# Softmax normalisation for the prompt tiles of prompt_band moved from the gate path to the probabilities on GpSimd, with the semaphore waits and instruction order that follow from it

A Trainium2 kernel in raw Bass, reviewed for correctness before it was run.

## The reference

~~~python
import jax, jax.numpy as jnp
from jax import lax
import numpy as np
D_MODEL = 1024
BATCH = 1
SEQ = 2048
DEPTH = 2
DEC_BATCH = 8
DEC_SEQ = 16
PAST_LEN = 128
CHUNK = 64
N_PAST_CHUNKS = 8
PAST_BAND = N_PAST_CHUNKS * CHUNK
BAND = (N_PAST_CHUNKS + 1) * CHUNK
MIX_WIDTH = 3 * D_MODEL // 4
X_WIDTH = D_MODEL // 4
D_INNER = MIX_WIDTH + X_WIDTH
HD_A = 64
H_A = MIX_WIDTH // HD_A
REL_CLIP = 128
DK_B = 128
DV_B = 128
H_B = MIX_WIDTH // DK_B
H_X = 4
HD_X = X_WIDTH // H_X
N_MEM = 256
N_MIXERS = 2
N_A = (DEPTH + 1) // 2
N_B = DEPTH // 2
D_PROJ = 3 * MIX_WIDTH + X_WIDTH + D_INNER
EPS = 1e-6
NEG = -1e30
F32 = jnp.float32
kernel_name = 'hybrid_streaming_encoder_step'
def rmsnorm(x, g):
    x32 = x.astype(F32)
    y = x32 * lax.rsqrt(jnp.mean(x32 * x32, axis=-1, keepdims=True) + EPS)
    return (y * g.astype(F32)).astype(x.dtype)
def heads(t, h, d):
    return t.reshape(*t.shape[:-1], h, d)
def rel_bias_lookup(table, dist):
    idx = jnp.clip(dist, -REL_CLIP, REL_CLIP) + REL_CLIP
    return table[:, idx].astype(F32)
def band_attn_prompt(q, k, v, table):
    b, t = q.shape[:2]
    nc = t // CHUNK
    qc = q.reshape(b, nc, CHUNK, H_A, HD_A)
    pad = ((0, 0), (N_PAST_CHUNKS, 0), (0, 0), (0, 0), (0, 0))
    kp = jnp.pad(k.reshape(b, nc, CHUNK, H_A, HD_A), pad)
    vp = jnp.pad(v.reshape(b, nc, CHUNK, H_A, HD_A), pad)
    kb = jnp.concatenate([kp[:, j:j + nc] for j in range(N_PAST_CHUNKS + 1)], axis=2)
    vb = jnp.concatenate([vp[:, j:j + nc] for j in range(N_PAST_CHUNKS + 1)], axis=2)
    s = jnp.einsum('bcqhd,bckhd->bchqk', qc, kb).astype(F32) * (HD_A ** -0.5)
    dist = PAST_BAND + jnp.arange(CHUNK)[:, None] - jnp.arange(BAND)[None, :]
    s = s + rel_bias_lookup(table, dist)
    valid = (jnp.arange(BAND) // CHUNK)[None, :] >= (N_PAST_CHUNKS - jnp.arange(nc))[:, None]
    s = jnp.where(valid[None, :, None, None, :], s, NEG)
    p = jax.nn.softmax(s, axis=-1).astype(v.dtype)
    o = jnp.einsum('bchqk,bckhd->bcqhd', p, vb)
    return o.reshape(b, t, MIX_WIDTH)
def band_attn_sample(q, k, v, k_cache, v_cache, table):
    b, s_len = q.shape[:2]
    L = k_cache.shape[1]
    kk = jnp.concatenate([k_cache.astype(k.dtype), k], axis=1)
    vv = jnp.concatenate([v_cache.astype(v.dtype), v], axis=1)
    s = jnp.einsum('bqhd,bkhd->bhqk', q, kk).astype(F32) * (HD_A ** -0.5)
    dist = L + jnp.arange(s_len)[:, None] - jnp.arange(L + s_len)[None, :]
    s = s + rel_bias_lookup(table, dist)
    p = jax.nn.softmax(s, axis=-1).astype(v.dtype)
    o = jnp.einsum('bhqk,bkhd->bqhd', p, vv)
    return o.reshape(b, s_len, MIX_WIDTH)
def hgrn2_inputs(a, b, c, lb):
    q = heads(a, H_B, DK_B).astype(F32)
    z = heads(b, H_B, DK_B).astype(F32)
    i = heads(c, H_B, DV_B).astype(F32)
    lbh = lb.reshape(H_B, DK_B)
    log_f = jnp.logaddexp(jnp.log(lbh), jnp.log1p(-lbh) + jax.nn.log_sigmoid(z))
    k = (1.0 - lbh) * jax.nn.sigmoid(-z)
    return q, k, i, log_f
def hgrn2_block(S, q, k, i, log_f):
    t = q.shape[1]
    A = jnp.cumsum(log_f, axis=1)
    causal = jnp.tril(jnp.ones((t, t), dtype=bool))
    diff = A[:, :, None] - A[:, None, :]
    decay = jnp.exp(jnp.where(causal[None, :, :, None, None], diff, -jnp.inf))
    attn = jnp.einsum('bthk,btshk,bshk->bhts', q, decay, k)
    o = jnp.einsum('bhts,bshv->bthv', attn, i) + jnp.einsum('bthk,bhkv->bthv', q * jnp.exp(A), S)
    a_last = A[:, -1]
    S_new = jnp.exp(a_last)[..., None] * S + jnp.einsum('bshk,bshv->bhkv', k * jnp.exp(a_last[:, None] - A), i)
    return S_new, o
def hgrn2_prompt(q, k, i, log_f):
    b, t = q.shape[:2]
    nb = t // CHUNK
    def to_blocks(u):
        return u.reshape(b, nb, CHUNK, *u.shape[2:]).swapaxes(0, 1)
    S0 = jnp.zeros((b, H_B, DK_B, DV_B), F32)
    S, o = lax.scan(lambda S, xs: hgrn2_block(S, *xs), S0,
                    (to_blocks(q), to_blocks(k), to_blocks(i), to_blocks(log_f)))
    return S, o.swapaxes(0, 1).reshape(b, t, H_B, DV_B)
def hgrn2_out(o, g, dtype):
    o = rmsnorm(o, g.reshape(H_B, DV_B))
    return o.reshape(*o.shape[:-2], MIX_WIDTH).astype(dtype)
def mem_kv(mem, g, w):
    kv = rmsnorm(mem, g) @ w
    return heads(kv[..., :X_WIDTH], H_X, HD_X), heads(kv[..., X_WIDTH:], H_X, HD_X)
def cross_attn(q, mk, mv):
    s = jnp.einsum('bthd,bmhd->bhtm', q, mk.astype(q.dtype)).astype(F32) * (HD_X ** -0.5)
    p = jax.nn.softmax(s, axis=-1).astype(q.dtype)
    o = jnp.einsum('bhtm,bmhd->bthd', p, mv.astype(q.dtype))
    return o.reshape(*o.shape[:-2], X_WIDTH)
def in_proj(x, g, w):
    p = rmsnorm(x, g) @ w
    m = MIX_WIDTH
    return (p[..., :m], p[..., m:2 * m], p[..., 2 * m:3 * m],
            heads(p[..., 3 * m:3 * m + X_WIDTH], H_X, HD_X), p[..., 3 * m + X_WIDTH:])
def out_proj(x, mix_o, xq, mk, mv, gate, w):
    y = jnp.concatenate([mix_o, cross_attn(xq, mk, mv)], axis=-1) * jax.nn.silu(gate)
    return x + y @ w
def setup_inputs(seed: int = 0) -> dict:
    key = jax.random.key(seed)
    ks = jax.random.split(key, 18)
    band_len = min(PAST_BAND, PAST_LEN)
    def nrm(k, shape, s=1.0):
        return s * jax.random.normal(k, shape, F32)
    return {
        'x_prompt': nrm(ks[0], (BATCH, SEQ, D_MODEL)),
        'x_sample': nrm(ks[1], (DEC_BATCH, DEC_SEQ, D_MODEL)),
        'cache_a_k': nrm(ks[2], (N_A, DEC_BATCH, band_len, H_A, HD_A)),
        'cache_a_v': nrm(ks[3], (N_A, DEC_BATCH, band_len, H_A, HD_A)),
        'state_b': nrm(ks[4], (N_B, DEC_BATCH, H_B, DK_B, DV_B), 0.3),
        'cache_mem_k': nrm(ks[5], (DEPTH, DEC_BATCH, N_MEM, H_X, HD_X)),
        'cache_mem_v': nrm(ks[6], (DEPTH, DEC_BATCH, N_MEM, H_X, HD_X)),
        'mem_prompt': nrm(ks[7], (BATCH, N_MEM, D_MODEL)),
        'ln_g': 1.0 + nrm(ks[8], (DEPTH, D_MODEL), 0.02),
        'w_in': nrm(ks[9], (DEPTH, D_MODEL, D_PROJ), D_MODEL ** -0.5),
        'w_out': nrm(ks[10], (DEPTH, D_INNER, D_MODEL), D_INNER ** -0.5),
        'rel_bias_table': nrm(ks[11], (N_A, H_A, 2 * REL_CLIP + 1), 0.5),
        'lower_bounds': nrm(ks[12], (N_B, MIX_WIDTH)),
        'hgrn_norm_g': 1.0 + nrm(ks[13], (N_B, MIX_WIDTH), 0.02),
        'mem_norm_g': 1.0 + nrm(ks[14], (DEPTH, D_MODEL), 0.02),
        'w_mem_kv': nrm(ks[15], (DEPTH, D_MODEL, 2 * X_WIDTH), D_MODEL ** -0.5),
        'final_g': 1.0 + nrm(ks[16], (D_MODEL,), 0.02),
    }
def reference(x_prompt, x_sample, cache_a_k, cache_a_v, state_b, cache_mem_k, cache_mem_v, mem_prompt,
              ln_g, w_in, w_out, rel_bias_table, lower_bounds, hgrn_norm_g, mem_norm_g, w_mem_kv, final_g):
    lb_all = jnp.cumsum(jax.nn.softmax(lower_bounds.astype(F32), axis=0), axis=0)
    lb_all = lb_all - lb_all[:1]
    xp, xs = x_prompt, x_sample
    ak_p, av_p, sb_p, mk_pl, mv_pl, ak_s, av_s, sb_s = [], [], [], [], [], [], [], []
    for l in range(DEPTH):
        j = l // N_MIXERS
        mk_p, mv_p = mem_kv(mem_prompt, mem_norm_g[l], w_mem_kv[l])
        a_p, b_p, c_p, xq_p, g_p = in_proj(xp, ln_g[l], w_in[l])
        a_s, b_s, c_s, xq_s, g_s = in_proj(xs, ln_g[l], w_in[l])
        if l % N_MIXERS == 0:
            k_p, v_p = heads(b_p, H_A, HD_A), heads(c_p, H_A, HD_A)
            o_p = band_attn_prompt(heads(a_p, H_A, HD_A), k_p, v_p, rel_bias_table[j])
            k_s, v_s = heads(b_s, H_A, HD_A), heads(c_s, H_A, HD_A)
            o_s = band_attn_sample(heads(a_s, H_A, HD_A), k_s, v_s, cache_a_k[j], cache_a_v[j], rel_bias_table[j])
            keep = min(PAST_BAND, k_p.shape[1])
            ak_p.append(k_p[:, -keep:])
            av_p.append(v_p[:, -keep:])
            ak_s.append(k_s)
            av_s.append(v_s)
        else:
            S_p, o = hgrn2_prompt(*hgrn2_inputs(a_p, b_p, c_p, lb_all[j]))
            o_p = hgrn2_out(o, hgrn_norm_g[j], xp.dtype)
            S_s, o = hgrn2_block(state_b[j].astype(F32), *hgrn2_inputs(a_s, b_s, c_s, lb_all[j]))
            o_s = hgrn2_out(o, hgrn_norm_g[j], xs.dtype)
            sb_p.append(S_p.astype(xp.dtype))
            sb_s.append(S_s.astype(state_b.dtype))
        xp = out_proj(xp, o_p, xq_p, mk_p, mv_p, g_p, w_out[l])
        xs = out_proj(xs, o_s, xq_s, cache_mem_k[l], cache_mem_v[l], g_s, w_out[l])
        mk_pl.append(mk_p)
        mv_pl.append(mv_p)
    y_prompt = rmsnorm(xp, final_g)
    y_sample = rmsnorm(xs, final_g)
    return (y_prompt, y_sample, jnp.stack(ak_p), jnp.stack(av_p), jnp.stack(sb_p), jnp.stack(mk_pl), jnp.stack(mv_pl),
            jnp.stack(ak_s), jnp.stack(av_s), jnp.stack(sb_s))
_drawn_inputs = setup_inputs
def setup_inputs(seed=0):
    import zlib
    import numpy as np
    out = dict(_drawn_inputs(seed))
    spreads = {}
    factors = {'hgrn_norm_g': 6.024, 'mem_norm_g': 2.773, 'final_g': 2.858}
    for name, (base, spread) in spreads.items():
        noise = np.random.default_rng([zlib.crc32(name.encode()), seed]).standard_normal(out[name].shape)
        drawn = base * np.exp(spread * noise) if base else spread * noise
        out[name] = __import__('jax').numpy.asarray(drawn.astype(out[name].dtype))
    for name, factor in factors.items():
        out[name] = (out[name] * factor).astype(out[name].dtype)
    return out
~~~

## The kernel before

This version passed the check below.

Parts that the change does not touch are left out, as marked.

~~~python
from contextlib import ExitStack
import concourse.bass as bass
from concourse import mybir
F32 = mybir.dt.float32
F32R = mybir.dt.float32r
U32 = mybir.dt.uint32
ALU = mybir.AluOpType
ACT = mybir.ActivationFunctionType
AX_X = mybir.AxisListType.X
P = 128
D = 1024
KD = D // P
SEQ = 2048
NT = SEQ // P
TS = NT
NTOK = SEQ + P
SB, SL = 8, 16
MIX = 768
MG = MIX // P
HA, HD = 12, 64
HX = 4
NMEM = 256
XW = HX * HD
NG = (3 * MIX + XW + D) // P
CHUNK = 64
BAND = 640
CLIP = 128
EPS = 1e-6
DEPTH = 2
BIG = 1e30
GQ, GK, GV, GX, GG = 0, MG, 2 * MG, 3 * MG, 3 * MG + 2
HALF, SHALF = 2 * P, P // 2
PASSES, TERMS, WPAIRS = NT // 4, 7, NG // 2
STEPS = TERMS * WPAIRS
ORDER = [0, 1, 2] + list(range(GG // 2, NG // 2)) + list(range(3, GG // 2))
# ... lines 36 to 50 left out
BLOCKS = [(0, 512), (512, 512), (1024, 384), (1408, 384), (1792, 384)]
NBLK = len(BLOCKS)
# ... lines 53 to 70 left out
class Semaphores:
# ... lines 72 to 75 left out
    def __call__(self, name):
        self.held.append(self.ctx.enter_context(self.nc.semaphore(name)))
        return self.held[-1]
    def software(self, name):
        return self._software.enter_context(self.nc.semaphore(name))
# ... lines 81 to 112 left out
class Early:
    COUNT, TILES = 5, [TS, 0, 1, 2, 3]
# ... lines 115 to 144 left out
class Opening:
    RING = 5
    SWIDE = 2 * P + P
# ... lines 148 to 196 left out
class Sample:
    STEPS = 4
# ... lines 199 to 245 left out
class Halves:
    SLOTS = TERMS + 2
    SUMS = {0: ((0, 0), (1, 1), ALU.add), 2: ((1, 0), (0, 0), ALU.subtract), 4: ((0, 1), (1, 1), ALU.subtract),
            5: ((0, 0), (0, 1), ALU.add), 6: ((1, 0), (1, 1), ALU.add)}
    PLAIN = {1: (0, 0), 3: (1, 1)}
# ... lines 251 to 278 left out
    MADE = {0: {0: 1, 2: 2, 4: 3, 5: 4, 6: 5}, 1: {0: 1, 6: 2, 2: 3, 5: 4, 4: 5}}
# ... lines 280 to 295 left out
class Terms:
    SUMS = {0: ((0, 0), (1, 1), ALU.add), 1: ((1, 0), (1, 1), ALU.add), 3: ((0, 0), (0, 1), ALU.add),
            5: ((1, 0), (0, 0), ALU.subtract), 6: ((0, 1), (1, 1), ALU.subtract)}
    PLAIN = {2: (1, 1), 4: (0, 0)}
    ON_DVE, ON_POOL = (0, 1, 3), (5, 6)
# ... lines 301 to 385 left out
class Room:
    WIDE = 2 * (HALF + SHALF)
# ... lines 388 to 402 left out
def hybrid_encoder(nc, x_prompt, x_sample, cache_a_k, cache_a_v, state_b, cache_mem_k, cache_mem_v, mem_prompt,
# ... lines 404 to 407 left out
    with top, nc.allow_non_contiguous_dma(reason="channel vectors onto partitions, and the small bias table"):
        def dram(name, shape):
            return nc.dram_tensor(name, shape, F32, kind="Internal").ap()
        def sb_in(ctx):
            return lambda name, shape, dt=F32: ctx.enter_context(nc.sbuf_tensor(name, shape, dt))
        def sb_far_in(ctx):
            return lambda name, shape, dt=F32: ctx.enter_context(nc.sbuf_tensor(name, shape, dt, side="right"))
        def ps_in(ctx):
            return lambda name, shape, dt=F32: ctx.enter_context(nc.psum_tensor(name, shape, dt))
# ... lines 417 to 510 left out
def begin(nc, sem, sb_in, ps_in, v, x, w, x_of, keep):
# ... lines 512 to 514 left out
    RING, PIECES, PER = 5, 8, 2
    order = ["m0", "m1", TS, 0, 1, 2, 3]
    S_ALL = len(order)
    s_in = [sem(f"bg_in{i}") for i in range(S_ALL)]
    HELD = [0, 1, 2, 3, 0, 1, 0, 1]
# ... lines 520 to 531 left out
    LAST = S_ALL - 1
# ... lines 533 to 538 left out
    with ExitStack() as ctx:
# ... lines 540 to 548 left out
        TP = [[ps(f"bg_tp{i}{h}", [P, 512]) for h in range(2)] for i in range(2)]
        KV = [ps(f"bg_kv{i}", [P, 512]) for i in range(4)]
# ... lines 551 to 778 left out
def project(nc, l, sem, ps_in, v, x, w, x_of, proj, keep, room, early, samp, opening):
    ident, g_ln, neg_half = v["ident"], v["g_ln"], v["neg_half"]
    ALL, TILES = PASSES * STEPS, 4 * (PASSES - 1)
# ... lines 782 to 788 left out
    TURNS = [(0, 0), (1, 0), (2, 0), (0, 1), (3, 1), (4, 1), (3, 0), (4, 0), (1, 1), (2, 1)]
    ON_ACT = [(2, 0), (4, 1), (4, 0), (2, 1)]
    LOWS = {5: 1, 6: 3, 8: 0, 10: 2, 12: 4, 13: 5, 14: 6}
    if l:
        x.evacuated = 8
    RAWS, TURNED = x.evacuated, len(TURNS) * l
# ... lines 795 to 802 left out
    COUNT = {plain: 0, gate: 1, forget: 2}
# ... lines 804 to 815 left out
    NOUT, LATER = (3, 13) if l else (2, 11)
    def stored(q):
        return 16 * sum(1 + 2 * (i < WPAIRS) for i in range(q % NOUT, q + 1, NOUT))
    with ExitStack() as ctx:
# ... lines 820 to 834 left out
        TP = ps(f"pj{l}_tp", [P, 512])
        SPACE = [B76[:, 0], B76[:, 1], B1[:], B52[:, 1], B4[:], B52[:, 0], TP[:], B3[:]]
        BANK = [B1[:], B52[:, 1], B4[:], B52[:, 0], B3[:], B76[:, 1], B76[:, 0]]
# ... lines 838 to 1247 left out
class Next:
    MASKED, BLK = 6, P // 4
    ROWS, LATE_ROWS = (0, 1, 2, 3, 6, 7, 4, 5), (6, 7)
# ... lines 1251 to 1269 left out
    def load_gate(self, sp, proj, t):
        sp.dma_start(self.gate[:, 0:3], self.cols(proj, GG, 3, t)).then_inc(self.s_ldg, 16)
        sp.dma_start(self.gate[:, 4:7], self.cols(proj, GG + 3, 3, t)).then_inc(self.s_ldg, 16)
        sp.dma_start(self.gate[:, 3:KD:4], self.cols(proj, GG + MG, 2, t)).then_inc(self.s_ldg, 16)
def sample_mix(nc, sem, sb_in, sb_far_in, ps_in, v, o_s, woh, wol, wor, samp, ahead):
    ident, proj, seqmask, neg_half = v["ident"], v["proj"], v["seqmask"], v["neg_half"]
    l, LEVELS, QUADS, QR, H3 = 1, 5, 4, 32, MG // 2
    ROWS, PLAIN_ROWS = Next.ROWS, (4, 5)
# ... lines 1278 to 1287 left out
    with ExitStack() as ctx:
# ... lines 1289 to 1311 left out
        XA = ps("sm_X", [P, 4 * 512])
        X = [XA[:, 512 * i:512 * (i + 1)] for i in range(4)]
        TP = [ps(f"sm_TP{i}", [P, 512]) for i in range(2)]
        OB = ps("sm_OB", [P, 1024])
# ... lines 1316 to 1325 left out
        with nc.Block() as block:
# ... lines 1327 to 1348 left out
            def _(pool):
# ... lines 1350 to 1379 left out
                pool.wait_ge(s_ms, 1)
                nc.gpsimd.tensor_tensor(rs[:], ms[:], neg_half[:, 0:MG], ALU.pow).then_inc(s_rs, 1)
            def masked(i):
                return 3 + 3 * i
            @block.tensor
            def _(pe):
# ... lines 1386 to 1429 left out
                def turn(u):
                    pe.wait_ge(s_exp, u + 1)
                    if u >= 2:
                        pe.wait_ge(s_xp, u - 1)
# ... lines 1434 to 1459 left out
                def sums(h):
                    hs = slice(h * P, (h + 1) * P)
                    pe.wait_ge(s_kz, h + 1)
                    if h == 0:
                        pe.wait_ge(s_exp, HX)
                    wait(pe, s_new, h)
                    for b in range(SB):
# ... lines 1467 to 1513 left out
            def _(dve):
# ... lines 1515 to 1570 left out
                for h in range(MG):
                    if h + 2 < MG:
                        spread_queries(h + 2)
                    if h == MG - 1:
                        dve.wait_ge(s_sq, MG)
                        nc.vector.tensor_scalar(ms[:], ssq[:], 1.0 / P, EPS, ALU.mult, ALU.add).then_inc(s_ms, 1)
                        dve.wait_ge(s_exp, HX)
                        nc.vector.reciprocal(rx[:], tot[:]).then_inc(s_rx, 1)
                        dve.wait_ge(s_pv, HX)
                        dve.wait_ge(s_rx, 1)
# ... lines 1581 to 1586 left out
                    if h < 4:
                        weights_low(h)
                dve.wait_ge(s_rs, 1)
                for at, n in ((0, 4), (4, 2)):
                    cs = slice(at * P, (at + n) * P)
# ... lines 1592 to 1594 left out
            def _(act):
# ... lines 1596 to 1602 left out
                def exp(u):
                    act.wait_ge(s_mn, u + 1)
                    nc.scalar.activation(se[u][:], se[u][:], ACT.Exp, bias=mn[:, u:u + 1], scale=-1.0,
                                         accum_out=tot[:, u:u + 1]).then_inc(s_exp, 1)
                def probs(u):
                    act.wait_ge(s_xt, u + 1)
                    nc.scalar.copy(pt[u][:], TP[u % 2][:]).then_inc(s_xp, 1)
                def decay(h):
                    act.wait_ge(s_o, h + 1)
# ... lines 1612 to 1649 left out
def prompt_band(nc, l, sem, sb_in, sb_far_in, ps_in, v, early, opening):
    ident, proj, mem_kT, mem_v, seqmask = (v[n] for n in ("ident", "proj", "mem_kT", "mem_v", "seqmask"))
    PAIRS, RING, LOW = KD, Opening.RING, 3
    TILES = NT + 1
    U_ALL = TILES * PAIRS
    XP, QUADS, QR = HX // 2, 4, 32
    SWIDE = Opening.SWIDE
    FIRST = (6, 0, 7, 1, 2, 3, 4, 5)
    s_sc, s_min, s_exp, s_rs, s_tp, s_eva, s_evd, s_pv, s_gr = (
        sem(f"pb_{n}") for n in ("sc", "min", "exp", "rs", "tp", "eva", "evd", "pv", "gr"))
    s_tv, s_va, s_vd, s_y, s_yh, s_yl, s_op, s_xadd, s_bias, s_rb = (
        sem(f"pb_{n}") for n in ("tv", "va", "vd", "y", "yh", "yl", "op", "xadd", "bias", "rb"))
    s_kt, s_kea, s_ked, s_tk, s_tka, s_tkd, s_off, s_wl, s_wh = (
        sem(f"pb_{n}") for n in ("kt", "kea", "ked", "tk", "tka", "tkd", "off", "wl", "wh"))
    s_ldk, s_ldx = ([sem(f"pb_{n}{i}") for i in range(2)] for n in ("ldk", "ldx"))
    s_ldq, s_ldv, s_ldg = ([first, sem(f"pb_{n}1")] for n, first in (("ldq", opening.s_ldq), ("ldv", opening.s_ldv), ("ldg", opening.s_ldg)))
    s_raw = opening.s_raw + [sem(f"pb_raw{i}") for i in range(3, PAIRS)]
    s_val = opening.s_val + [sem(f"pb_val{i}") for i in range(3, PAIRS)]
    s_w = [sem(f"pb_w{k}") for k in range(KD)]
    s_pb1, s_pb2, s_vo = (sem(f"pb_{n}") for n in ("pb1", "pb2", "vo"))
    s_sb = opening.s_sb
    s_ko, s_last = early.s_ko, early.s_last
    s_stx = [sem.software(f"pb_stx{i}") for i in range(2)]
    with ExitStack() as ctx:
# ... lines 1674 to 1707 left out
        SC, TP = [six[:, 0], six[:, 1]], six[:, 2]
        OB = ps("pb_OB", [P, 512])
        OP = ps("pb_OP", [P, 512])
# ... lines 1711 to 1714 left out
        KEYS = [own, late, [opening.k2], [own[0]], [late[0]], [vspare[:, 0]], [own[0]], [late[0]]]
        VALS = [[vspare[:, 0], vspare[:, 1]], [vspare[:, 2], kspare], [opening.v2], [own[1]], [late[1]], [vspare[:, 1]],
                [vspare[:, 2]], [own[1]]]
        TURN = [OP[:], SC[0][:, 512:1024], SC[1][:, 512:1024]]
# ... lines 1719 to 1731 left out
        def group_of(T, p):
            return p if T else (p - XP) % KD
        def tiles_of(T, p):
            if T == 0:
                return 4 if p < XP else 3
# ... lines 1737 to 1745 left out
        def rounds_before(p):
            return sum(rounds(i) for i in range(p))
        def gate_loads(job):
            return 16 * (job // 2 + 1) + (16 if job % 2 == 0 else 0)
        def sum_of(job, half):
# ... lines 1751 to 1755 left out
        FROM = [[0, 1536], [896, 2432]]
# ... lines 1757 to 1766 left out
        with nc.Block() as block:
            @block.sync
            def _(sp):
# ... lines 1770 to 1778 left out
                def load_values(T):
                    wait(sp, s_tv, T)
                    sp.dma_start(tT[:], cols(GV, MG, T)).then_inc(s_ldv[T % 2], 16)
                def load_gate(job):
                    wait(sp, s_y, 2 * job - 2)
                    sp.dma_start(gt[job % 2][:], cols(GG, KD, job)).then_inc(s_ldg[job % 2], 16)
                def load_x(job):
                    wait(sp, s_stx[job % 2], 16 * (job // 2))
# ... lines 1787 to 1808 left out
                def store_values(T):
                    sp.wait_ge(s_va, T + 1)
                    sp.wait_ge(s_vd, T + 1)
                    if T == 0:
                        out = v["a_v_sample"][0].rearrange("b s h d -> (b s) (h d)")
# ... lines 1814 to 1877 left out
                for i in range(4):
                    sp.wait_ge(s_tka, i + 2)
                    sp.wait_ge(s_tkd, i + 2)
                    sp.dma_start(v["a_k_prompt"][0, 0, i * P:(i + 1) * P].rearrange("p h d -> p (h d)"),
                                 (pt[i][1][:] if i < 2 else q[i - 2][:].rearrange("p g n -> p (g n)"))).then_inc(s_ko, 16)
                sp.wait_ge(s_xadd, 2 * NT + 2)
                sp.dma_start(v["x_mid"][tile_of(NT)], xt[NT % 2][:]).then_inc(s_last, 16)
                sp.wait_ge(s_vo, 16 * 5)
            @block.gpsimd
            def _(pool):
                def store(job):
                    pool.wait_ge(s_xadd, 2 * job + 2)
                    pool.dma_start(v["x_mid"][tile_of(job)], xt[job % 2][:]).then_inc(s_stx[job % 2], 16)
                def spread(u):
                    at = 2 * (u % 2)
                    pool.wait_ge(s_rs, u + 1)
                    wait(pool, s_tp, 2 * u - 2)
                    nc.gpsimd.tensor_copy(rb[u % 2][:].rearrange("p (h n) -> p h n", n=HD),
                                          rs[:, at:at + 2].unsqueeze(2).to_broadcast([P, 2, HD])).then_inc(s_rb, 1)
                for u in range(U_ALL):
                    T, p = step(u)
                    n = tiles_of(T, p)
                    spread(u)
                    if p == 0:
                        pool.wait_ge(s_ldg[T % 2], gate_loads(T))
                    pool.wait_ge(s_evd, 2 * u + 2)
                    nc.gpsimd.tensor_tensor(gt[T % 2][:, p], gt[T % 2][:, p], pt[u % 2][1][:, n * P:(n + 1) * P], ALU.mult
                                            ).then_inc(s_gr, 1)
                    if T == 0 and p == 5:
                        pool.wait_ge(s_pb1, 16)
                        pool.wait_ge(s_gr, u + 1)
                        nc.gpsimd.memset(bias[0:64, :, BAND - CHUNK:], BIG).then_inc(s_bias, 1)
                        pool.wait_ge(s_bias, 1)
                    if T == 1 and p == MG:
                        pool.wait_ge(s_pb2, 16)
                        pool.wait_ge(s_gr, u + 1)
                        nc.gpsimd.memset(bias[64:P, :, 0:CHUNK], BIG).then_inc(s_bias, 1)
                        pool.wait_ge(s_bias, 2)
                    if T and p == PAIRS - 1:
                        store(T - 1)
                for t in range(early.COUNT):
                    early.root(nc, pool, t)
            @block.tensor
            def _(pe):
                def keys_turn(p, r):
                    n = rounds_before(p) + r
                    if r == 0:
                        pe.wait_ge(s_raw[p], 16 * len(KEYS[p]))
# ... lines 1926 to 1932 left out
                def scores_sample(u, p):
                    done = rounds_before(p + 1)
                    pe.wait_ge(s_kea, (done + 1) // 2)
                    pe.wait_ge(s_ked, done // 2)
                    wait(pe, s_min, 2 * u)
                    for qd in range(QUADS):
# ... lines 1939 to 1956 left out
                def scores(u):
# ... lines 1958 to 1967 left out
                    elif u > PAIRS + 1:
                        pe.wait_ge(s_eva, 2 * u - 1 - u % 2)
                        pe.wait_ge(s_evd, 2 * u - 1 - u % 2)
                        if p == 0:
                            pe.wait_ge(s_va, T + 1)
                            pe.wait_ge(s_vd, T + 1)
                    if is_cross(T, p):
                        for h in range(2):
# ... lines 1976 to 1981 left out
                    while at < n:
# ... lines 1983 to 1987 left out
                        for h in range(2):
# ... lines 1989 to 1992 left out
                            if done:
                                ins.then_inc(s_sc, done)
                        at += size
                def turn(u, h):
                    T, p = step(u)
                    n = tiles_of(T, p)
                    low = low_of(n)
                    done = 2 * u + h
                    to = turned_to(u, h)
                    pe.wait_ge(s_exp, done + 1)
                    if T == 0:
                        wait(pe, s_eva, done)
                        wait(pe, s_evd, done)
                    elif u % 2 == 0:
                        pe.wait_ge(s_exp if is_cross(T, p) else s_min, 2 * u + 3)
                    elif h == 0 and u % 2:
                        pe.wait_ge(s_eva, 2 * u - 1)
                        pe.wait_ge(s_evd, 2 * u - 1)
                    if u == 0 and h == 0:
                        pe.wait_ge(s_tka, 1)
                        pe.wait_ge(s_tkd, 1)
                    if T == 0 and p == MG + 1 and h == 0:
                        pe.wait_ge(s_va, 2)
                        pe.wait_ge(s_vd, 2)
                    for i in range(n):
                        at = i * P if i < low else 512 + (i - low) * P
                        ins = nc.tensor.transpose(to[:, at:at + P], se[u % 2][h][:, i * P:(i + 1) * P], ident[:])
                    if h:
                        pe.wait_ge(s_rb, u + 1)
                        at = 512 + (n - low) * P
                        ins = nc.tensor.transpose(to[:, at:at + P], rb[u % 2][:], ident[:])
                    ins.then_inc(s_tp, 1)
                def values_sample(p):
                    pt_of = pt[p % 2]
                    slot = p % 4 * P
                    pe.wait_ge(s_val[p], 16 * (len(VALS[p]) + (1 if p == 1 else 0)))
                    if p >= XP:
# ... lines 2030 to 2051 left out
                def values(u):
# ... lines 2053 to 2056 left out
                    if p % 4 == 0:
                        wait(pe, s_y, 2 * T + p // 4)
                    if T == 0:
                        values_sample(p).then_inc(s_pv, 1)
# ... lines 2061 to 2078 left out
                def turn_values(T):
                    pe.wait_ge(s_ldv[T % 2], 16 * (T // 2 + 1))
                    wait(pe, s_eva, 2 * (PAIRS * (T - 1) + MG + 1))
                    wait(pe, s_evd, 2 * (PAIRS * (T - 1) + MG + 1))
                    turn_six(TP if T < 2 else SC[1], lambda g: tT[:, g]).then_inc(s_tv, 1)
                def turn_keys(n, T):
                    slot = T % RING
                    if n == 0:
                        pe.wait_ge(s_ldk[0], 16)
                        pe.wait_ge(s_va, 1)
                        pe.wait_ge(s_vd, 1)
                    else:
                        pe.wait_ge(s_eva, 2 * U_ALL)
                        pe.wait_ge(s_evd, 2 * U_ALL)
                        pe.wait_ge(s_tka, n)
                        pe.wait_ge(s_tkd, n)
                    turn_six(TP, lambda g: kring[:, g, slot * P:(slot + 1) * P]).then_inc(s_tk, 1)
                def project(job, first, last):
                    for n in range(first, last):
                        c, part = divmod(n, 3)
                        half, k = divmod(c, KD)
                        if part == 0 and k == 0 and (job, half) != (NT, 1):
                            wait(pe, s_xadd, 2 * job + half)
                        if part == 0 and k % 4 == 0:
                            pe.wait_ge(s_yh, 2 * job + k // 4 + 1)
                        if part == 2 and k % 4 == 0:
                            pe.wait_ge(s_yl, 2 * job + k // 4 + 1)
                        if job == 0 and part == 0 and half == 0:
                            pe.wait_ge(s_wl, FIRST.index(group_of(0, k)) + 1)
# ... lines 2108 to 2111 left out
                        if k == KD - 1 and part == 2:
                            ins.then_inc(s_op, 1)
                for r in range(4):
                    keys_turn(0, r)
# ... lines 2116 to 2128 left out
                    turn(p, 1)
                    if p + 2 < PAIRS:
                        keys_turn(p + 2, 1)
                    if p == MG:
                        turn_values(1)
                    values(p)
                scores(PAIRS + 1)
                for u in range(PAIRS, U_ALL, 2):
                    T, p = step(u)
                    lead = 3 if p == 0 and T > 1 else 0
                    project(T - 1, 6 * p, 6 * p + lead)
                    turn(u, 0)
                    project(T - 1, 6 * p + lead, 6 * p + 3 + lead)
                    turn(u, 1)
                    project(T - 1, 6 * p + 3 + lead, 6 * p + 6 + lead)
                    turn(u + 1, 0)
                    project(T - 1, 6 * p + 6 + lead, 6 * p + 9)
                    if p == MG and T < NT:
                        turn_values(T + 1)
# ... lines 2148 to 2159 left out
            def _(dve):
                def low_min(u, h):
                    T, p = step(u)
                    at = 2 * (u % 2) + h
# ... lines 2164 to 2174 left out
                    else:
                        if p == 0 and h == 0 and T <= 2:
                            dve.wait_ge(s_bias, T)
                        add = bias[:, 2 * p + h, (RING - n) * P:]
                    nc.vector.tensor_tensor_reduce(se[u % 2][h][:, 0:n * P], scores_at(u, h, 0, n), add, 1.0, 3e38, ALU.add, ALU.min,
                                                   mn[:, at:at + 1]).then_inc(s_min, 1)
                def inverse(u):
                    at = 2 * (u % 2)
                    dve.wait_ge(s_exp, 2 * u + 2)
                    nc.vector.reciprocal(rs[:, at:at + 2], tot[:, at:at + 2]).then_inc(s_rs, 1)
                def high(u, h):
                    T, p = step(u)
                    n = tiles_of(T, p)
                    low = low_of(n)
                    dve.wait_ge(s_tp, 2 * u + h + 1)
                    if h:
                        wait(dve, s_gr, u - 1)
                    width = (n - low + h) * P
                    if width:
                        ins = nc.vector.tensor_copy(pt[u % 2][h][:, low * P:low * P + width], turned_to(u, h)[:, 512:512 + width])
                    else:
                        ins = nc.vector.memset(pt[u % 2][h][:, BAND:BAND + 1], 0.0)
                    ins.then_inc(s_evd, 1)
                def keys_high(p, r):
                    n = rounds_before(p) + r
                    dve.wait_ge(s_kt, n + 1)
                    if p < XP:
# ... lines 2202 to 2207 left out
                def values_high(T):
                    dve.wait_ge(s_tv, T + 1)
                    if T == RING:
                        dve.wait_ge(s_vo, 16)
                    nc.vector.tensor_copy(vring[:, T % RING, 384:MIX], (TP if T < 2 else SC[1])[:, 512:896]).then_inc(s_vd, 1)
                def keys_out_high(n, dst):
                    dve.wait_ge(s_tk, n + 1)
# ... lines 2215 to 2220 left out
                def gate(job, b):
                    wait(dve, s_op, 2 * job - 2)
                    if job == 0 and b == 0:
                        for i in range(2):
                            dve.wait_ge(opening.s_st[i], opening.stores[i])
                    nc.vector.tensor_tensor(y_of(y, job, b), OB[:], gt[job % 2][:, 4 * b:4 * b + 4].rearrange("p k n -> p (k n)"),
                                            ALU.mult).then_inc(s_y, 1)
                def low_part(job, b):
                    dve.wait_ge(s_yh, 2 * job + b + 1)
                    nc.vector.tensor_tensor(y_of(yl, job, b), y_of(y, job, b),
                                            yh[job % 2][:, 4 * b:4 * b + 4].bitcast(F32).rearrange("p k n -> p (k n)"),
                                            ALU.subtract).then_inc(s_yl, 1)
                def add(job, half):
                    dve.wait_ge(s_op, 2 * job + half + 1)
                    dve.wait_ge(s_ldx[job % 2], 16 * (job // 2 + 1))
                    cs = slice(half * 512, half * 512 + 512)
                    nc.vector.tensor_tensor(xt[job % 2][:, cs], xt[job % 2][:, cs], sum_of(job, half), ALU.add).then_inc(s_xadd, 1)
                link = Chain(dve, s_off)
                link(nc.vector.tensor_reduce(par[:], seqmask[:].rearrange("p (b two) -> p two b", two=2), AX_X, ALU.add))
# ... lines 2240 to 2249 left out
                for p in range(PAIRS):
# ... lines 2251 to 2260 left out
                        weights_low(chunk_of(p - 1))
                    if p % 4 == 3:
                        dve.wait_ge(s_pv, p + 1)
                        dve.wait_ge(s_gr, p + 1)
                        gate(0, p // 4)
                    if p == MG:
                        values_high(1)
                low_min(PAIRS + 1, 0)
                low_min(PAIRS + 1, 1)
                inverse(PAIRS)
                for u in range(PAIRS, U_ALL, 2):
                    T, p = step(u)
                    high(u, 0)
                    inverse(u + 1)
                    high(u, 1)
                    if u == PAIRS:
                        weights_low(5)
                    high(u + 1, 0)
                    if p == MG and T < NT:
                        values_high(T + 1)
                    if u == PAIRS:
                        weights_low(6)
                    high(u + 1, 1)
                    if p % 4 == 0:
                        low_part(T - 1 if p == 0 else T, 1 - p // 4)
                    else:
                        add(T - 1, p // 4)
                    if u + 2 < U_ALL:
                        for v in (u + 2, u + 3):
                            low_min(v, 0)
                            low_min(v, 1)
                        inverse(u + 2)
                    if u == PAIRS:
                        weights_low(7)
                    if p % 4 == 2:
                        dve.wait_ge(s_pv, u + 2)
                        dve.wait_ge(s_gr, u + 2)
                        gate(T, p // 4)
                low_part(NT, 1)
                for i in range(4):
                    keys_out_high(i + 1, pt[i][1][:] if i < 2 else q[i - 2][:].rearrange("p g n -> p (g n)"))
                    early.mean(nc, dve, i)
                    if i:
                        early.scale(nc, dve, i - 1)
                    if i == 2:
                        add(NT, 0)
                early.scale(nc, dve, 3)
                early.mean(nc, dve, 4)
                early.scale(nc, dve, 4)
                add(NT, 1)
            @block.scalar
            def _(act):
                def exp(u, h):
                    T, p = step(u)
                    at = 2 * (u % 2) + h
                    act.wait_ge(s_min, 2 * u + h + 1)
                    if u >= 2:
                        act.wait_ge(s_rs, u - 1)
                    n = tiles_of(T, p) * P
                    src = scores_at(u, h, u % 2, NMEM // P) if is_cross(T, p) else se[u % 2][h][:, 0:n]
                    nc.scalar.activation(se[u % 2][h][:, 0:n], src, ACT.Exp, bias=mn[:, at:at + 1], scale=-1.0,
                                         accum_out=tot[:, at:at + 1]).then_inc(s_exp, 1)
                def low(u, h):
                    T, p = step(u)
                    at = low_of(tiles_of(T, p)) * P
                    act.wait_ge(s_tp, 2 * u + h + 1)
                    nc.scalar.copy(pt[u % 2][h][:, 0:at], turned_to(u, h)[:, 0:at]).then_inc(s_eva, 1)
                def keys_low(p, r):
                    n = rounds_before(p) + r
# ... lines 2330 to 2334 left out
                        ins = nc.scalar.copy(kring[:, 2 * r:2 * r + 2, turned_half(p)], TURN[n % 3].rearrange("p (a n) -> p a n", a=2))
                    ins.then_inc(s_kea, 1)
                def values_low(T):
                    act.wait_ge(s_tv, T + 1)
                    if T == RING:
                        act.wait_ge(s_vo, 16)
                    nc.scalar.copy(vring[:, T % RING, 0:384], (TP if T < 2 else SC[1])[:, 0:384]).then_inc(s_va, 1)
                def keys_out_low(n, dst):
                    act.wait_ge(s_tk, n + 1)
                    if n:
                        act.wait_ge(s_gr, U_ALL)
                    nc.scalar.copy(dst[:, 0:384], TP[:, 0:384]).then_inc(s_tka, 1)
                def weights_high(i):
                    k = FIRST[i]
                    act.wait_ge(s_w[k], 16)
                    nc.scalar.copy(woh[:, k], wraw[:, k]).then_inc(s_wh, 1)
                def y_high(job, b):
                    act.wait_ge(s_y, 2 * job + b + 1)
                    if job >= 2:
                        act.wait_ge(s_op, 2 * job - 2)
                    if job == 0 and b == 0:
                        for i in range(2):
                            act.wait_ge(opening.s_st[i], opening.stores[i])
                    nc.scalar.copy(yh[job % 2][:, 4 * b:4 * b + 4].rearrange("p k n -> p (k n)"), y_of(y, job, b)
                                   ).then_inc(s_yh, 1)
                nc.scalar.activation(warm[:], ident[:, 0:1], ACT.Exp)
                keys_low(0, 0)
# ... lines 2362 to 2407 left out
def prompt_hgrn(nc, l, sem, sb_in, ps_in, v, o_s, woh, wol, wor, ahead):
    ident, proj, mem_kT, mem_v, neg_half = (v[n] for n in ("ident", "proj", "mem_kT", "mem_v", "neg_half"))
    LEVELS, MASKED, STEPS, CHUNKS, LATE, BLK = 8, Next.MASKED, 7, 2 * KD, 11, Next.BLK
    JOBS = NT + 1
# ... lines 2412 to 2425 left out
    with ExitStack() as ctx:
# ... lines 2427 to 2450 left out
        SC = [ps(f"hg_SC{i}", [P, 512]) for i in range(3)]
        TP = ps("hg_TP", [P, 1024])
        OB = [ps(f"hg_OB{i}", [P, 512]) for i in range(2)]
        OP = ps("hg_OP", [P, 512])
        GROUPS = (0, 1, 2, 6, 3, 4, 5, 7)
        def heads_of(c):
            return [(h, slice(h * P, (h + 1) * P), slice((h - H3 * c) * P, (h - H3 * c + 1) * P)) for h in range(H3 * c, H3 * c + H3)]
        def three(a):
            return a.rearrange("p (h n) -> p h n", n=P)
        def two(a, width):
            return a[:].rearrange("p (n two m) -> p n two m", two=2, m=width)
        def tile_of(job):
# ... lines 2463 to 2478 left out
        with nc.Block() as block:
            @block.sync
            def _(sp):
                def load_values(t):
                    wait(sp, s_tv, t)
                    ahead.load_values(sp, proj, t)
                def load_queries(t):
# ... lines 2486 to 2492 left out
                def load_gate(job):
                    sp.wait_ge(s_y, 2 * job)
                    ahead.load_gate(sp, proj, tile_of(job))
                def load_x(job):
# ... lines 2497 to 2516 left out
            def _(pool):
# ... lines 2518 to 2521 left out
                def power(t, c):
                    pool.wait_ge(s_ms, 2 * t + c + 1)
                    wait(pool, s_o, 2 * t + c - 1)
                    cs = slice(H3 * c, H3 * c + H3)
                    nc.gpsimd.tensor_tensor(rs6[:, cs], ms[:, cs], neg_half[:, cs], ALU.pow).then_inc(s_rs, 1)
                def spread(t):
                    pool.wait_ge(s_inv, t + 1)
                    wait(pool, s_kn, 2 * t)
                    nc.gpsimd.tensor_copy(rb[:], rs[:].unsqueeze(2).to_broadcast([P, HX, HD])).then_inc(s_rb, 1)
                def final_power(job):
                    at = job % 2
# ... lines 2533 to 2541 left out
                def gate_sums(t):
                    pool.wait_ge(s_ldg, 48 * (t + 2))
                    for c in range(2):
                        pool.wait_ge(s_knd if c else s_kna, t + 1)
                        nc.gpsimd.tensor_tensor(gt[:, 4 * c + 3], gt[:, 4 * c + 3], knat[:, c, 384:512], ALU.mult).then_inc(s_gm, 1)
                for t in range(NT):
                    if t:
# ... lines 2549 to 2564 left out
            N_INIT = 3
            @block.tensor
            def _(pe):
                def claim(t, what):
                    n = place_of[t, what]
                    if n >= 3:
                        t0, before = owner[n - 3]
                        if isinstance(before, tuple):
# ... lines 2573 to 2575 left out
                            else:
                                pe.wait_ge(s_exp, HX * t0 + 2 * (c + 1))
                        elif before < MASKED:
                            pe.wait_ge(s_cp, MASKED * t0 + before + 1)
# ... lines 2580 to 2609 left out
                def turn_values(t):
# ... lines 2611 to 2614 left out
                    else:
                        pe.wait_ge(s_y, 2)
                    for h in range(MG):
                        at = (h % 3) * P + 512 * (h // 3)
                        ins = nc.tensor.transpose(TP[:, at:at + P], tT[:, h], ident[:])
                    ins.then_inc(s_tv, 1)
                def turn_outputs(job, c):
                    if job:
# ... lines 2623 to 2633 left out
                def project(job, first, last):
                    for c in range(first, last):
                        half, s = divmod(c, KD)
                        to = sum_of(job, half)
                        if s == 0:
                            wait(pe, s_xadd, 2 * job if job == JOBS - 1 else 2 * job + half)
                        if s % 4 == 0:
                            pe.wait_ge(s_yh, 2 * job + s // 4 + 1)
                        cs = slice(half * 512, half * 512 + 512)
                        g = GROUPS[s]
                        nc.tensor.matmul(to[:], yh[:, s], woh[:, g, cs], start=(s == 0), stop=False)
                        nc.tensor.matmul(to[:], yh[:, s], wol[:, g, cs], start=False, stop=False)
                        if s % 4 == 0:
                            pe.wait_ge(s_yl, 2 * job + s // 4 + 1)
                        ins = nc.tensor.matmul(to[:], yl[:, s], woh[:, g, cs], start=False, stop=(s == KD - 1))
                        if s == KD - 1:
                            ins.then_inc(s_op, 1)
                def cross_scores(t):
                    pe.wait_ge(s_ldq, 16 * (t + 1))
# ... lines 2653 to 2659 left out
                def cross_turn(t):
                    pe.wait_ge(s_y, 2 * t + 2)
                    for c in range(2):
                        pe.wait_ge(s_exp, HX * t + HX)
                        for i in range(4):
                            at = 512 * c + i * P
# ... lines 2666 to 2677 left out
                def turn_keys(t):
                    pe.wait_ge(s_st, STEPS * t + STEPS)
                    pe.wait_ge(s_ca, STEPS * t + STEPS)
                    pe.wait_ge(s_rb, t + 1)
                    pe.wait_ge(s_xa, t + 1)
                    pe.wait_ge(s_xd, t + 1)
# ... lines 2684 to 2758 left out
            def _(dve):
# ... lines 2760 to 2763 left out
                def norm(t, c):
                    dve.wait_ge(s_rs, 2 * t + c + 1)
                    wait(dve, s_ot, 2 * t + c + 1)
                    nc.vector.tensor_tensor(three(o[:, 384 * c:384 * c + 384]), three(OB[c][:, 0:384]),
# ... lines 2768 to 2775 left out
                def gate(job, c):
                    dve.wait_ge(s_ot, 2 * job + c + 1)
                    dve.wait_ge(s_ldg, 48 * (job + 1))
                    g = gt[:, 4 * c:4 * c + 4].rearrange("p k n -> p (k n)")
                    if job == 0:
# ... lines 2781 to 3022 left out
_INS = ['x_prompt', 'x_sample', 'cache_a_k', 'cache_a_v', 'state_b', 'cache_mem_k', 'cache_mem_v', 'mem_prompt',
        'ln_g', 'w_in', 'w_out', 'rel_bias_table', 'lower_bounds', 'hgrn_norm_g', 'mem_norm_g', 'w_mem_kv', 'final_g']
_OUTS = [(1, 2048, 1024), (8, 16, 1024), (1, 1, 512, 12, 64), (1, 1, 512, 12, 64), (1, 1, 6, 128, 128),
         (2, 1, 256, 4, 64), (2, 1, 256, 4, 64), (1, 8, 16, 12, 64), (1, 8, 16, 12, 64), (1, 8, 6, 128, 128)]
def kernel(**inputs):
# ... lines 3028 to 3033 left out
    for name in _INS:
        a = _np.ascontiguousarray(inputs[name])
        arrays[f"in_{name}_dram"] = a
        args.append(nc.dram_tensor(f"in_{name}_dram", a.shape, _mybir.dt.from_np(a.dtype), kind="ExternalInput").ap())
    for i, shape in enumerate(_OUTS):
        args.append(nc.dram_tensor(f"out_{i}_dram", shape, F32, kind="ExternalOutput").ap())
# ... lines 3040 to 3043 left out
~~~

## The change

For the sixteen prompt tiles, the probabilities in `se` are multiplied by the reciprocal row sum on GpSimd before TensorE transposes them. The extra transpose of the spread reciprocals, its evacuation and the GpSimd multiply into the gate then disappear for these tiles, and the sample tile keeps the old path. The reciprocals are taken per head so that normalisation can start earlier. Three matmuls of the output projection are moved ahead of the first transposes of a trip to cover the longer chain.

~~~diff
--- before.py
+++ after.py
@@ -1656,10 +1656,10 @@
     SWIDE = Opening.SWIDE
     FIRST = (6, 0, 7, 1, 2, 3, 4, 5)
     s_sc, s_min, s_exp, s_rs, s_tp, s_eva, s_evd, s_pv, s_gr = (
         sem(f"pb_{n}") for n in ("sc", "min", "exp", "rs", "tp", "eva", "evd", "pv", "gr"))
-    s_tv, s_va, s_vd, s_y, s_yh, s_yl, s_op, s_xadd, s_bias, s_rb = (
-        sem(f"pb_{n}") for n in ("tv", "va", "vd", "y", "yh", "yl", "op", "xadd", "bias", "rb"))
+    s_tv, s_va, s_vd, s_y, s_yh, s_yl, s_op, s_xadd, s_bias, s_rb, s_nm = (
+        sem(f"pb_{n}") for n in ("tv", "va", "vd", "y", "yh", "yl", "op", "xadd", "bias", "rb", "nm"))
     s_kt, s_kea, s_ked, s_tk, s_tka, s_tkd, s_off, s_wl, s_wh = (
         sem(f"pb_{n}") for n in ("kt", "kea", "ked", "tk", "tka", "tkd", "off", "wl", "wh"))
     s_ldk, s_ldx = ([sem(f"pb_{n}{i}") for i in range(2)] for n in ("ldk", "ldx"))
     s_ldq, s_ldv, s_ldg = ([first, sem(f"pb_{n}1")] for n, first in (("ldq", opening.s_ldq), ("ldv", opening.s_ldv), ("ldg", opening.s_ldg)))
@@ -1893,28 +1893,35 @@
                     pool.wait_ge(s_rs, u + 1)
                     wait(pool, s_tp, 2 * u - 2)
                     nc.gpsimd.tensor_copy(rb[u % 2][:].rearrange("p (h n) -> p h n", n=HD),
                                           rs[:, at:at + 2].unsqueeze(2).to_broadcast([P, 2, HD])).then_inc(s_rb, 1)
-                for u in range(U_ALL):
+                def normalise(u, h):
                     T, p = step(u)
-                    n = tiles_of(T, p)
+                    at, n = 2 * (u % 2) + h, tiles_of(T, p) * P
+                    pool.wait_ge(s_rs, 2 * u - PAIRS + h + 1)
+                    nc.gpsimd.tensor_scalar(se[u % 2][h][:, 0:n], se[u % 2][h][:, 0:n], rs[:, at:at + 1], None, ALU.mult
+                                            ).then_inc(s_nm, 1)
+                for u in range(PAIRS):
+                    n = tiles_of(0, u)
                     spread(u)
-                    if p == 0:
-                        pool.wait_ge(s_ldg[T % 2], gate_loads(T))
+                    if u == 0:
+                        pool.wait_ge(s_ldg[0], gate_loads(0))
                     pool.wait_ge(s_evd, 2 * u + 2)
-                    nc.gpsimd.tensor_tensor(gt[T % 2][:, p], gt[T % 2][:, p], pt[u % 2][1][:, n * P:(n + 1) * P], ALU.mult
+                    nc.gpsimd.tensor_tensor(gt[0][:, u], gt[0][:, u], pt[u % 2][1][:, n * P:(n + 1) * P], ALU.mult
                                             ).then_inc(s_gr, 1)
-                    if T == 0 and p == 5:
+                    if u == 5:
                         pool.wait_ge(s_pb1, 16)
                         pool.wait_ge(s_gr, u + 1)
                         nc.gpsimd.memset(bias[0:64, :, BAND - CHUNK:], BIG).then_inc(s_bias, 1)
                         pool.wait_ge(s_bias, 1)
+                for u in range(PAIRS, U_ALL):
+                    T, p = step(u)
+                    for h in range(2):
+                        normalise(u, h)
                     if T == 1 and p == MG:
                         pool.wait_ge(s_pb2, 16)
-                        pool.wait_ge(s_gr, u + 1)
                         nc.gpsimd.memset(bias[64:P, :, 0:CHUNK], BIG).then_inc(s_bias, 1)
-                        pool.wait_ge(s_bias, 2)
-                    if T and p == PAIRS - 1:
+                    if p == PAIRS - 1:
                         store(T - 1)
                 for t in range(early.COUNT):
                     early.root(nc, pool, t)
             @block.tensor
@@ -1998,9 +2005,12 @@
                     n = tiles_of(T, p)
                     low = low_of(n)
                     done = 2 * u + h
                     to = turned_to(u, h)
-                    pe.wait_ge(s_exp, done + 1)
+                    if T:
+                        pe.wait_ge(s_nm, done - 2 * PAIRS + 1)
+                    else:
+                        pe.wait_ge(s_exp, done + 1)
                     if T == 0:
                         wait(pe, s_eva, done)
                         wait(pe, s_evd, done)
                     elif u % 2 == 0:
@@ -2016,9 +2026,9 @@
                         pe.wait_ge(s_vd, 2)
                     for i in range(n):
                         at = i * P if i < low else 512 + (i - low) * P
                         ins = nc.tensor.transpose(to[:, at:at + P], se[u % 2][h][:, i * P:(i + 1) * P], ident[:])
-                    if h:
+                    if h and T == 0:
                         pe.wait_ge(s_rb, u + 1)
                         at = 512 + (n - low) * P
                         ins = nc.tensor.transpose(to[:, at:at + P], rb[u % 2][:], ident[:])
                     ins.then_inc(s_tp, 1)
@@ -2134,9 +2144,9 @@
                     values(p)
                 scores(PAIRS + 1)
                 for u in range(PAIRS, U_ALL, 2):
                     T, p = step(u)
-                    lead = 3 if p == 0 and T > 1 else 0
+                    lead = 3 if p or T > 1 else 0
                     project(T - 1, 6 * p, 6 * p + lead)
                     turn(u, 0)
                     project(T - 1, 6 * p + lead, 6 * p + 3 + lead)
                     turn(u, 1)
@@ -2181,16 +2191,20 @@
                 def inverse(u):
                     at = 2 * (u % 2)
                     dve.wait_ge(s_exp, 2 * u + 2)
                     nc.vector.reciprocal(rs[:, at:at + 2], tot[:, at:at + 2]).then_inc(s_rs, 1)
+                def inverse_of(u, h):
+                    at = 2 * (u % 2) + h
+                    dve.wait_ge(s_exp, 2 * u + h + 1)
+                    nc.vector.reciprocal(rs[:, at:at + 1], tot[:, at:at + 1]).then_inc(s_rs, 1)
                 def high(u, h):
                     T, p = step(u)
                     n = tiles_of(T, p)
                     low = low_of(n)
                     dve.wait_ge(s_tp, 2 * u + h + 1)
-                    if h:
+                    if h and u < PAIRS + 2:
                         wait(dve, s_gr, u - 1)
-                    width = (n - low + h) * P
+                    width = (n - low + (h if T == 0 else 0)) * P
                     if width:
                         ins = nc.vector.tensor_copy(pt[u % 2][h][:, low * P:low * P + width], turned_to(u, h)[:, 512:512 + width])
                     else:
                         ins = nc.vector.memset(pt[u % 2][h][:, BAND:BAND + 1], 0.0)
@@ -2266,13 +2280,15 @@
                     if p == MG:
                         values_high(1)
                 low_min(PAIRS + 1, 0)
                 low_min(PAIRS + 1, 1)
-                inverse(PAIRS)
+                inverse_of(PAIRS, 0)
+                inverse_of(PAIRS, 1)
                 for u in range(PAIRS, U_ALL, 2):
                     T, p = step(u)
+                    inverse_of(u + 1, 0)
                     high(u, 0)
-                    inverse(u + 1)
+                    inverse_of(u + 1, 1)
                     high(u, 1)
                     if u == PAIRS:
                         weights_low(5)
                     high(u + 1, 0)
@@ -2285,17 +2301,19 @@
                         low_part(T - 1 if p == 0 else T, 1 - p // 4)
                     else:
                         add(T - 1, p // 4)
                     if u + 2 < U_ALL:
-                        for v in (u + 2, u + 3):
-                            low_min(v, 0)
-                            low_min(v, 1)
-                        inverse(u + 2)
+                        low_min(u + 2, 0)
+                        low_min(u + 2, 1)
+                        low_min(u + 3, 0)
+                        inverse_of(u + 2, 0)
+                        low_min(u + 3, 1)
+                        inverse_of(u + 2, 1)
                     if u == PAIRS:
                         weights_low(7)
                     if p % 4 == 2:
                         dve.wait_ge(s_pv, u + 2)
-                        dve.wait_ge(s_gr, u + 2)
+                        dve.wait_ge(s_ldg[T % 2], gate_loads(T))
                         gate(T, p // 4)
                 low_part(NT, 1)
                 for i in range(4):
                     keys_out_high(i + 1, pt[i][1][:] if i < 2 else q[i - 2][:].rearrange("p g n -> p (g n)"))
@@ -2313,9 +2331,9 @@
                 def exp(u, h):
                     T, p = step(u)
                     at = 2 * (u % 2) + h
                     act.wait_ge(s_min, 2 * u + h + 1)
-                    if u >= 2:
+                    if 2 <= u < PAIRS + 2:
                         act.wait_ge(s_rs, u - 1)
                     n = tiles_of(T, p) * P
                     src = scores_at(u, h, u % 2, NMEM // P) if is_cross(T, p) else se[u % 2][h][:, 0:n]
                     nc.scalar.activation(se[u % 2][h][:, 0:n], src, ACT.Exp, bias=mn[:, at:at + 1], scale=-1.0,
@@ -2340,10 +2358,8 @@
                         act.wait_ge(s_vo, 16)
                     nc.scalar.copy(vring[:, T % RING, 0:384], (TP if T < 2 else SC[1])[:, 0:384]).then_inc(s_va, 1)
                 def keys_out_low(n, dst):
                     act.wait_ge(s_tk, n + 1)
-                    if n:
-                        act.wait_ge(s_gr, U_ALL)
                     nc.scalar.copy(dst[:, 0:384], TP[:, 0:384]).then_inc(s_tka, 1)
                 def weights_high(i):
                     k = FIRST[i]
                     act.wait_ge(s_w[k], 16)
~~~

## The check

The check is the build for the chip, then a run in the instruction-level simulator with its race detector on. The run must end, and the outputs must be finite and agree with the reference within bounds. The ways it can end:

A. it passes
B. a data race: two accesses to the same memory (SBUF, PSUM or DRAM) that nothing orders, a PSUM bank conflict among them
C. a semaphore race: a wait that different increments can meet, or an increment or clear that is not ordered with a wait and can change what the wait sees
D. deadlock or hang: instructions wait on each other for ever, whether the build finds the cycle, the simulator stops, or the run times out
E. NaN or inf turns up in an output or on the way
F. wrong values: finite, but they differ from the reference by more than the check allows
G. a read of memory that was never written or still holds another tile's data, or an access out of bounds
H. the build refuses the kernel: no space, an operand or instruction that the hardware rules do not allow, or a check of the builder such as low-precision accumulation
I. the chip stops the program with an error

## The review, before the run

The riskiest part is the new chain exp → reciprocal → `normalise` → transpose, so its counts come first.

**s_rs.** The sample phase increments it eight times, through `inverse(0..7)`. After that, `inverse_of(u, h)` gives one increment per head. The increment for (u, h) is number 8 + 2(u−8) + h + 1 = 2u − 8 + h + 1, which is exactly `2 * u - PAIRS + h + 1`. DVE issues (8,0), (8,1), (9,0), (9,1), (10,0) and so on, in order. `exp` at u = 8, 9 still waits for 7 and 8, which are old-style counts.

**s_nm.** GpSimd issues (8,0), (8,1), (9,0) and so on. PE waits for `done - 2 * PAIRS + 1`, so 1, 2, 3. These match.

**se.** `exp` writes it, DVE waits `s_exp`, GpSimd waits `s_rs`, and PE waits `s_nm`. The next writer, `low_min(u+2, h)`, follows `high(u, h)`, which waited `s_tp`. For cross heads, `exp(u+2, h)` waits `s_min` behind the same point.

**rs.** `inverse_of(u+2, h)` follows `high(u, h)`, so `normalise(u, h)` has finished reading. At u = 9 the earlier reader is `spread(7)`, covered through `s_rb`, `turn(7,1)` and `high(7,1)`.

**tot.** From u = 10, `exp` no longer waits `s_rs`. It waits `s_min` for `low_min(u, h)`, which DVE issues after `inverse_of(u-2, h)`. This relies on in-order completion of DVE. It is the place that deserves the least trust, but the increment sits on the later DVE instruction. `mn` is covered directly, because DVE waited `s_exp` for each head before overwriting it.

**PSUM.** `turn` used to learn from `s_exp` that the scores had been read. `s_nm` implies that through `s_rs`. The waits for 2u+3 on `s_min` or `s_exp`, and for 2u−1 on the evacuations, are untouched.

**pt and s_gr.** `s_gr` now stops at 8. `high` waits for it only up to u = 9, where it needs 8. The visible later waits are gone: the second memset, the prompt `gate` and `keys_out_low`. For `keys_out_low`, `s_tk` follows the last `values` on PE, and GpSimd's last read of `pt` was at u = 7. With one tile, `width` is 0 for both heads and the memset touches column 640, which nothing in these tiles reads.

**Gate.** DVE waits `s_ldg[T % 2]`. Job 0 needs 32, job 1 needs 16, job 2 needs 48 and job 16 needs 160. `load_gate(T+2)` waits for the `s_y` of `gate(T, 1)`, so two loads never mix on one semaphore.

**Bias.** The second memset runs after `normalise(14, 1)` and before T = 2 needs `s_bias` 2. Tile T = 1 starts at column 512, away from columns 0–63. Dropping the self-waits removes no data dependency.

**Deadlock.** `inverse_of(u+1, 0)` now stands before `high(u, 0)`. It needs `exp(u+1, 0)`, whose scores were reduced in the previous trip. The cross branch of `turn(u, 0)` already needed that exponential. The four low minima and reciprocals at the end of a trip need nothing later. `store(T-1)` waits `s_xadd` 2T after GpSimd has issued all the normalisations that this addition depends on.

**lead.** At p = 2, n = 14 needs `s_yl` 2·job + 2, from `low_part` in trip p = 0. For job 0, n = 12 also needs `s_wl` 5, and weights 5 to 7 follow in trip u = 8. At p = 4, n = 24 needs `add(job, 0)` from trip p = 2. The piece up to `6 * p + 9` becomes empty and nothing is projected twice.

**Numerics.** Each head's rows are divided by their own sum, which is at least about 1. `OB` then multiplies the unscaled gate, which is the same algebra.

**Remaining doubt.** An `s_gr` wait could sit in omitted lines, one more semaphore could exhaust the supply, or the builder could refuse the GpSimd `tensor_scalar`.

Chances: A 76%, B 7%, C 3%, D 7%, E 1%, F 2%, G 1%, H 3%, I 0%.

Forecast: A

## The result

The version failed with a data race.

~~~text
RaceCondition: Serialization hazard (Pool instruction with Q7 core 4 writing SBUF partitions 64-79 then Pool instruction with Q7 core 0 writing SBUF partitions 64-79): the earlier instruction is Pool instruction #114 and engine Pool is only synchronized with Pool instructions through #112 when the current instruction issues; two Q7 cores both reading, or both writing, the same 16 SBUF partitions at the same time can corrupt data and hang the Pool engine (seen on trn2 hardware). Make the Pool engine wait for the earlier instruction's completion before it issues the current one.
Earlier instruction:
I-11430 :  PL TensorScalarPtr wait:S[pb_rs]>=22 out=[dt.float32@pb_se01_set:[[640, 128], [1, 256]]] in=[dt.float32@pb_se01_set:[[640, 128], [1, 256]], dt.float32@pb_rs_set+1:[[4, 128], [1, 1]]] op0=AluOpType.mult reverse0=False op1=AluOpType.bypass reverse1=False apply_transpose=False is_tensor_scalar_addr=False is_scalar_tensor_tensor=False is_tensor_tensor_scan=False negate_second_output=False  update:S[pb_nm]++1
Current instruction:
I-11432 :  PL Memset wait:S[pb_pb2]>=16 out=[dt.float32@pb_bias_set+491520:[[7680, 64], [640, 12], [1, 64]]] mode=Const constant=1900671690  update:S[pb_bias]++1
~~~

## The repair

A later version passed the same check. Against the failing version:

~~~diff
--- before.py
+++ after.py
@@ -1913,19 +1913,21 @@
                         pool.wait_ge(s_gr, u + 1)
                         nc.gpsimd.memset(bias[0:64, :, BAND - CHUNK:], BIG).then_inc(s_bias, 1)
                         pool.wait_ge(s_bias, 1)
                 for u in range(PAIRS, U_ALL):
                     T, p = step(u)
                     for h in range(2):
                         normalise(u, h)
                     if T == 1 and p == MG:
                         pool.wait_ge(s_pb2, 16)
+                        pool.wait_ge(s_nm, 2 * (u - PAIRS) + 2)
                         nc.gpsimd.memset(bias[64:P, :, 0:CHUNK], BIG).then_inc(s_bias, 1)
+                        pool.wait_ge(s_bias, 2)
                     if p == PAIRS - 1:
                         store(T - 1)
                 for t in range(early.COUNT):
                     early.root(nc, pool, t)
             @block.tensor
             def _(pe):
                 def keys_turn(p, r):
                     n = rounds_before(p) + r
                     if r == 0:
~~~

## Why

The second bias memset lost both waits that separated it from its neighbours on GpSimd. The change deleted these two lines around it:

`pool.wait_ge(s_gr, u + 1)`
`pool.wait_ge(s_bias, 2)`

In the version that passed, the Pool instruction before the memset was the gate product, and the `s_gr` wait made Pool wait for its completion. After the change the preceding instruction is `normalise(u, 1)`, which counts on `s_nm`. No wait on `s_nm` was put in place of the old one.

**The two instructions.** The earlier one waits `S[pb_rs]>=22`. From `2 * u - PAIRS + h + 1` = 22 with `PAIRS` = 8 it follows that 2u + h = 29, so it is `normalise(14, 1)`. Trip u = 14 is T = 1, p = 6 = `MG`, the trip that holds the memset. The width of 256 and the operand `pb_rs_set+1` agree with a cross pair and `at` = 1.

The two outputs lie in different tensors, `pb_se01_set` and `pb_bias_set`, so no byte is written twice. What overlaps is the group of partitions, reached by different cores. The product covers 128 partitions, and the tool gives partitions 64-79 to core 4. The memset's offset is 491520 = 64 · 7680, so it covers partitions 64 to 127. The tool gives its partitions 64-79 to core 0. Two cores could therefore write the same sixteen partitions at once.

**What Pool knew.** The memset's own wait, `pool.wait_ge(s_pb2, 16)`, has a count that fits a DMA, whose issue is in omitted lines; by the tool's message it did not cover the latest Pool work.

The `s_rs` wait carries some knowledge, but not enough. DVE issues `inverse_of(14, 1)` at the end of trip u = 12, after `high(13, 1)`. That waited for `turn(13, 1)`, which waited for `s_nm` 27 − 16 + 1 = 12. So Pool knew that products through `normalise(13, 1)` were complete. `normalise(14, 0)` and `normalise(14, 1)`, numbers 13 and 14 on `s_nm`, were still open. If consecutive products have consecutive numbers, these are #113 and #114, which fits the tool's "only synchronized with Pool instructions through #112".

The Trainium skill's "GPSIMD Engine Reference" states the underlying rule. Each core goes on to the next Pool instruction once its own share is done, so program order does not keep the cores apart.

**The repair.** `pool.wait_ge(s_nm, 2 * (u - PAIRS) + 2)` evaluates to 14 at u = 14. That is the completion count of `normalise(14, 1)`, and it covers number 13 too. It removes the reported hazard and is a cure, because the memset now issues only after all the product's writes have landed.

`pool.wait_ge(s_bias, 2)` guards the opposite side: the memset, then `normalise(15, 0)`, which writes all 128 partitions again. That product waits only for `s_rs` 23, the increment of `inverse_of(15, 0)`. DVE issues that at the top of trip u = 14, before the `s_bias` wait in `low_min(16, 0)` at the end of the trip. So nothing else in the printed code ordered the memset before `normalise(15, 0)`.

The failing run stopped at the first hazard and the two lines were run together. A version with only the first line was not run; by the same rule it should report the mirrored pair. Neither line of the repair is unrelated to the fault.

The evidence does not settle how often the two instructions would really overlap in time. The passing repair changed nothing else, so the remaining waits of the change satisfied the check.

## On a chip

It can fail there: the tool's message says that two Q7 cores writing the same 16 partitions at the same time can corrupt data and hang the Pool engine, and that this was seen on trn2 hardware. The skill's GPSIMD page supports the overlap, since it says that consecutive Pool instructions are not a barrier between cores. How likely the overlap is in this kernel is not shown.

## The review in hindsight

The step that went wrong is "Dropping the self-waits removes no data dependency." The sentence is true for bytes, since `bias` and `se` are different tensors. It was taken as sufficient, on the assumption that instructions of one engine need ordering only where their bytes meet. On GpSimd eight cores share an instruction and run ahead separately, so a wait on the engine's own semaphore also keeps cores apart. The review listed "the second memset" among the lost `s_gr` waits and, for the bias, checked the memset's place in the order and its column range. Its statement that the memset "runs after `normalise(14, 1)`" took program order for order of execution.

The diff held the signs. Both deleted waits were Pool waiting on Pool, with no operand to explain them. The first memset keeps its `pool.wait_ge(s_gr, u + 1)` and `pool.wait_ge(s_bias, 1)`. The memset's slice begins at partition 64, while `normalise` covers all partitions. The question to ask was which core serves partition 64 in each instruction. The exact assignment, core 0 against core 4, comes from the tool's message.

The review's own formulas for `s_rs` and `s_nm` were right, and they identify the failing trip. Its closing doubts looked for an `s_gr` wait in omitted lines, the semaphore supply and the builder, away from this place.

## What to carry to other kernels

On GpSimd, consecutive instructions are not ordered between the eight cores, so a wait of Pool on its own semaphore can be needed even when the two instructions touch different tensors. When a change replaces the Pool work before or after an instruction that starts at a different partition, look at the partitions that each core reads and writes, and wait for completion on both sides. When a producer moves to a new semaphore, move each self-wait on that producer to the new one and work out its count again; do not delete it because no data dependency is visible.
